# A change to a kernel

A Trainium2 kernel in raw Bass. Each change is traced through the code before it is run; then its result is given, and at the end why.

## The inputs

From the reference program:

~~~python
D_MODEL = 1024
BATCH = 1
SEQ = 1024
DEPTH = 2
DEC_BATCH = 8
DEC_SEQ = 4
PAST_LEN = 4096
PAGE_SIZE = 128
N_MIXERS = 2
HEAD_DIM = 64
A_HEADS = 12
A_KV_HEADS = 4
A_GROUP = A_HEADS // A_KV_HEADS
WINDOW = 128
BLOCK = 128
W_BUF = min(WINDOW, PAST_LEN)
B_WIDTH = 768
B_GROUPS = 4
B_GROUP_DIM = B_WIDTH // B_GROUPS
CHUNK = 128
X_HEADS = 4
X_WIDTH = X_HEADS * HEAD_DIM
N_MEM = 256
D_FF = 2816
CONV_W = 3
N_A = (DEPTH + 1) // 2
N_B = DEPTH // 2
A_Q = A_HEADS * HEAD_DIM
A_KV = A_KV_HEADS * HEAD_DIM
A_IN = A_Q + 2 * A_KV + X_WIDTH
A_OUT = A_Q + X_WIDTH
B_IN = 2 * B_WIDTH + X_WIDTH
B_OUT = B_WIDTH + X_WIDTH
EPS = 1e-6
NEG = -1e30
kernel_name = 'swa_sink_gmlp_chunk_memattn_convffn_step'
~~~

The reference program's inputs, by name, type and shape:

~~~text
x_prompt: float32 [1, 1024, 1024]
x_sample: float32 [8, 4, 1024]
cache_win_k: float32 [1, 8, 128, 4, 64]
cache_win_v: float32 [1, 8, 128, 4, 64]
cache_mem_k: float32 [2, 8, 256, 4, 64]
cache_mem_v: float32 [2, 8, 256, 4, 64]
state_conv: float32 [2, 8, 2, 2816]
mem_prompt: float32 [1, 256, 1024]
norm1_g: float32 [2, 1024]
norm2_g: float32 [2, 1024]
mem_norm_g: float32 [2, 1024]
w_in_a: float32 [1, 1024, 1536]
q_norm_a: float32 [1, 64]
k_norm_a: float32 [1, 64]
sinks_a: float32 [1, 12]
w_out_a: float32 [1, 1024, 1024]
w_in_b: float32 [1, 1024, 1792]
v_norm_b: float32 [1, 768]
w_s_b: float32 [1, 4, 128, 128]
b_s_b: float32 [1, 4, 128]
w_out_b: float32 [1, 1024, 1024]
w_mem_kv: float32 [2, 1024, 512]
xq_norm: float32 [2, 64]
xk_norm: float32 [2, 64]
w_ffn_in: float32 [2, 1024, 5632]
conv_w: float32 [2, 3, 2816]
conv_b: float32 [2, 2816]
w_down: float32 [2, 2816, 1024]
~~~

## The kernel

This version passes the check below. Parts that the changes do not touch are left out, as marked.

~~~python
from contextlib import ExitStack
import concourse.bass as bass
from concourse import mybir
F32 = mybir.dt.float32
F32R = mybir.dt.float32r
ACT = mybir.ActivationFunctionType
ALU = mybir.AluOpType
AX = mybir.AxisListType.X
P = 128
D_MODEL = 1024
KD = D_MODEL // P
SEQ = 1024
DEC_BATCH = 8
DEC_SEQ = 4
TS = DEC_BATCH * DEC_SEQ
T = TS + SEQ
NCH = 3
CH = T // NCH
BLOCK = 128
NB = SEQ // BLOCK
HD = 64
A_KV = 4
N_MEM = 256
D_FF = 2816
NF = D_FF // P
NG = NF // 2
EPS = 1e-6
# ... lines 28 to 34 stand in the diff
R_OUTB = R_INB + IN_B
R_FFN[1] = R_OUTB + OUT_U
S_INA = N_MEMU
S_OUTA = S_INA + IN_A
S_FFN = [S_OUTA + OUT_U, 0]
S_INB = S_FFN[0] + FFN_UNITS
S_OUTB = S_INB + IN_B
S_FFN[1] = S_OUTB + OUT_U
N_STREAM = S_FFN[1] + FFN_UNITS
SEL_ALL = 10
# ... lines 45 to 51 stand in the diff
    return list(range(IN_A)) if layer == 0 else [12, 13, *range(6, 12), *range(6)]
def stat_tiles(layer):
# ... lines 54 to 57 left out
    return [(q // NCH, q % NCH, 1 + q % 5, q - 4 if q >= 5 else None) for q in range(30)]
def spread_b(q):
# ... lines 60 to 69 stand in the diff
        out += [("swa", q, 2 * b) for q in range(6) for b in range(NB // 2)]
    return out
def item(layer, n):
    kind, q, b = item_pairs(layer)[n // 2]
# ... lines 74 to 85 left out
CUT_ORDER = ([6, 7, 0, 1, 2, 3, 4, 5], [0, 1, 2, 3, 4, 5, 6, 7])
# ... lines 87 to 92 left out
def hybrid_step(nc, d, o, slopes):
    ctx = ExitStack()
    with ctx:
        cursor = [(nc.sbuf_base + 31) // 32 * 32]
        def size(shape):
            n = 4
            for s in shape[1:]:
                n *= s
            return (n + 31) // 32 * 32
        def put(name, shape, dt=F32):
            t = nc.alloc_sbuf_tensor_at(name, shape, dt, offset=cursor[0])
            cursor[0] += size(shape)
            return t
        def sem(name):
            return ctx.enter_context(nc.semaphore(name))
        x = put("x", [P, KD, T])
        raw = put("raw", [P, 2, D_MODEL])
        w_hi = put("w_hi", [P, 2, D_MODEL], F32R)
        w_lo = put("w_lo", [P, 2, D_MODEL], F32R)
        ident = put("ident", [P, P])
        sel = put("sel", [P, NSEL, 32])
        gain = put("gain", [P, 6, KD])
        hgain = put("hgain", [P, 6])
        qgain = put("qgain", [P, 3])
        vgain = put("vgain", [P, 6])
        cols = put("cols", [P, 8])
        sink_p = put("sink_p", [P, 12])
        sink_s = put("sink_s", [P, 3])
# ... lines 121 to 128 stand in the diff
        h_hi = put("h_hi", [P, KD, T], F32R)
        h_lo = put("h_lo", [P, KD, T], F32R)
        r_at = cursor[0]
        cursor[0] = h_at
# ... lines 133 to 137 left out
        s_p = put("s_p", [P, 4, N_MEM])
# ... lines 139 to 170 stand in the diff
        bias = put("bias", [P, 2, 2, 256])
        stat = put("stat", [P, 4, 3, 2])
# ... lines 173 to 176 left out
        cursor[0] = r_at + 10 * size([P, T])
        p_t = put("p_t", [P, 2, 2 * 2 * P])
        cursor[0] = keep_at
# ... lines 180 to 185 left out
        cursor[0] = gate_at
        vn_tok = put("vn_tok", [P, 2, 768])
        mixed = put("mixed", [P, 2, 6 * P])
        cursor[0] = gate_at
# ... lines 190 to 192 left out
        cursor[0] = end_b
# ... lines 194 to 196 left out
        cursor[0] = r_at
# ... lines 198 to 204 left out
        assert cursor[0] <= keep_at - size([P, NSEL, P])
        top = nc.sbuf_usable_end // 32 * 32
        cursor[0] = top - (2 * size([P, T]) + size([P, 4, CH]) + 2 * size([P, CH]))
# ... lines 208 to 213 stand in the diff
        rb = put("rb", [P, T])
        assert mix_at + size([P, 2, T]) <= rb_at and gate_at + size([P, 2, T]) <= rb_at
        assert end_a <= top and end_b <= top, (end_a, end_b, top)
        ps = ctx.enter_context(nc.psum_tensor("ps", [P, 8, 512], F32))
        def banks(b, n, width):
# ... lines 219 to 225 stand in the diff
        hi_cut = sem("hi_cut")
        prepped = sem("units_prepared")
# ... lines 228 to 233 stand in the diff
        recip = sem("rstd_written")
        spread = sem("rstd_spread")
        rb_taken = sem("rstd_of_tokens_written")
        h_cut = sem("h_high_parts")
        h_ready = sem("h_low_parts")
        outs = sem("outputs_written")
        state_stored = sem("conv_state_written")
# ... lines 241 to 253 stand in the diff
        for l in range(2):
            names = ("z_sq", "z_stat", "z_root", "z_rstd", "z_spread", "z_normed", "turned", "turned_taken",
# ... lines 256 to 260 left out
            mx.append({n: sem(f"{n}{l}") for n in names if l == 1 or n not in gate_names})
        a_pre, c0_done, conv1, conv_done, silued, c_scaled, g_cut, g_done = (
            [sem(f"{n}{l}") for l in range(2)] for n in
            ("prefix_copied", "conv_started", "conv_tap1", "conv_done", "silu_done", "silu_scaled", "g_high",
             "g_ready"))
# ... lines 266 to 287 stand in the diff
                sp.dma_start(s_k[:, i, :, 0:BLOCK], d["s_k"][:, i]).then_inc(m["caches"], 16)
            sp.dma_start(s_mk[0][:, :, :, :], d["s_mk"][0]).then_inc(m["caches"], 16)
            sp.wait_ge(freed[0], 3 * ((R_INA + IN_A) // 2))
            sp.wait_ge(freed[1], 3 * ((R_INA + IN_A) // 2))
            sp.dma_start(o["win_v_p"], z[:, 10:12, T - BLOCK:T]).then_inc(v_stored, 16)
# ... lines 293 to 307 left out
        def _(pool):
            def low(slot, n, hi, lo):
                pool.wait_ge(hi_cut, n + 1)
                pool.tensor_tensor(lo, raw[:, slot], hi.bitcast(F32), ALU.subtract).then_inc(prepped, 1)
            def low_up(n, slot_n, slot_r):
                low(slot_n, n, w_hi[:, slot_r], w_lo[:, slot_r])
            def low_down(n, slot_n, q):
                low(slot_n, n, d_hi[:, q], d_lo[:, q])
# ... lines 316 to 324 stand in the diff
                with pool.Fori(0, pairs) as i:
# ... lines 326 to 352 left out
            for l in range(2):
# ... lines 354 to 371 left out
                def sample_step(step):
# ... lines 373 to 378 left out
                    if step == "memory norm":
                        pool.wait_ge(m["s_recip"], 3 if l == 0 else 1)
                        v = s_p[:, 3, :]
# ... lines 382 to 387 stand in the diff
                for it, (kind, q, b) in enumerate(item_pairs(l)):
# ... lines 389 to 411 left out
        def _(pe):
            def products(out, hi_w, lo_w, hi_x, lo_x, ks, first=True, last=True, landed=None):
                ins = None
                for n, k in enumerate(ks):
                    if landed is not None:
                        landed(k)
                    a, b = hi_w(k), lo_w(k)
                    pe.matmul(out, a, hi_x(k), start=(first and n == 0), stop=False)
# ... lines 420 to 445 stand in the diff
                mm.then_inc(ssq_sum, 1)
            def norm_spread(w, c):
                pe.wait_ge(recip, w + 1)
                if c == 2:
                    pe.wait_ge(rb_taken, NCH * w + 1)
                pe.matmul(ps[:, 6 + c % 2, 0:CH], sel_t[32 * c:32 * c + 32, SEL_ALL, :], rstd[32 * c:32 * c + 32, :],
                          start=True, stop=True).then_inc(spread, 1)
            def first_units(w, n, r, early=None):
                unit(n, r, 0, w=w)
                norm_stat(w)
                def after(c):
                    if c == 1:
                        norm_spread(w, 0)
                        norm_spread(w, 1)
# ... lines 460 to 484 stand in the diff
                    for t in range(4):
                        mm = pe.matmul(ps[0:32, 7, 0:N_MEM], sel[:, t, :], mk_sq[:, t, :], start=(t == 0),
                                       stop=(t == 3))
                    mm.then_inc(mem_st, 1)
                if u in (3, 4):
                    pe.wait_ge(mem_rs, 2)
                    if u == 4:
                        pe.wait_ge(mem_kn, 2)
                    for t in range(2 * (u - 3), 2 * (u - 3) + 2):
                        pe.matmul(ps[:, 7, (t % 2) * N_MEM:(t % 2 + 1) * N_MEM], sel_t[0:32, t, :], mem_rstd[:, :],
                                  start=True, stop=True).then_inc(mem_bc, 1)
                if u in (5, 6):
                    l = u - 5
                    if u == 5:
                        pe.wait_ge(mem_kn, 4)
                    else:
                        pe.wait_ge(mem_vd, 1)
                    for kc in range(2):
                        for t in range(2):
                            mm = pe.transpose(ps[:, 7, (kc * 2 + t) * P:(kc * 2 + t + 1) * P],
                                              mv_t[:, 2 * l + t, kc * P:(kc + 1) * P], ident[:, :])
                    mm.then_inc(mem_vt, 1)
            def mixer_stats(l, tiles, m, t):
                idx = tiles.index(t)
                pe.wait_ge(m["z_sq"], idx + 1)
                zs = z_sq if l == 0 else z_sq1
                for c in range(NCH):
                    mm = pe.matmul(ps[32 * c:32 * c + 32, 6, 0:CH], sel[:, sel_of(l, t), :],
                                   zs[:, idx % 2, c * CH:(c + 1) * CH], start=(idx == 0),
                                   stop=(idx == len(tiles) - 1), skip_group_check=True)
                mm.then_inc(m["z_stat"], 1)
# ... lines 516 to 699 left out
            for l in range(2):
# ... lines 701 to 724 stand in the diff
                            pe.wait_ge(m["turned_taken"], q - 1)
                        bank = 7 if q % 2 == 0 else 0
                        for b in ([2 * q, 2 * q + 1] if q < 4 else [8]):
                            w, t0 = (BLOCK, TS + b * BLOCK) if b < 8 else (TS, 0)
# ... lines 729 to 796 left out
        @block.scalar
# ... lines 798 to 810 stand in the diff
                    act.wait_ge(*free)
                if turn is not None:
                    act.wait_ge(consts, 16 * NCONST)
                scopy(dst, raw[:, slot]).then_inc(hi_cut, 1)
            def high_up(n, r):
                high_of_unit(n, n % 2, w_hi[:, r % 2], (proj, 3 * (r - 1)) if r >= 2 else None)
            def square(w, e):
                oo, c = e // NCH, e % NCH
                src = x[:, oo, c * CH:(c + 1) * CH]
                if oo == 0:
                    if w >= 1:
                        act.wait_ge(ssq_sum, w)
# ... lines 823 to 883 stand in the diff
                    act.activation(mem_root_t[:, :], ps[0:32, 7, 0:N_MEM], ACT.Sqrt, bias=cols[0:32, 0:1],
                                   scale=1.0 / HD).then_inc(mem_root, 1)
                if u in (5, 6):
                    l = u - 5
                    act.wait_ge(mem_vt, l + 1)
                    scopy(mem_v[:, l, :, :], ps[:, 7, :].rearrange("p (k f) -> p k f", k=2)).then_inc(mem_vd, 1)
                if u == 6:
                    act.wait_ge(mem_kn, 4)
                    act.dma_start(o["mem_k"], mem_k[:, :, :]).then_inc(outs, 16)
                    n_out[0] += 1
# ... lines 894 to 1044 left out
            for l in range(2):
                m = mx[l]
# ... lines 1047 to 1060 stand in the diff
                        act.activation(z[:, t, :], z[:, t, :], ACT.Gelu).then_inc(m["gelud"], 1)
                    if t in tiles:
                        if l == 1 and t < 12:
                            act.wait_ge(m["gelud"], u - 1)
                        if u >= 2:
# ... lines 1066 to 1072 stand in the diff
                                       scale=cols[0:96, 1 + l:2 + l]).then_inc(m["z_root"], 1)
                if l == 0:
                    for q in range(5):
                        act.wait_ge(m["turned"], q + 1)
                        bank = 7 if q % 2 == 0 else 0
# ... lines 1078 to 1131 left out
            for oo in range(KD):
                act.wait_ge(dn_added, 24 * (2 * NG - 1) + 3 * (oo + 1))
                act.dma_start(o["y"][:, oo], x[:, oo]).then_inc(outs, 16)
# ... lines 1135 to 1152 stand in the diff
                STT(out=h_lo[:, k, cs], in0=x[:, k, cs], scalar=gain[:, g_i, k:k + 1], in1=h_hi[:, k, cs].bitcast(F32),
                    op0=ALU.mult, op1=ALU.subtract).then_inc(h_ready, 1)
# ... lines 1155 to 1189 stand in the diff
                    dve.reciprocal(mem_rstd[:, :], mem_root_t[:, :]).then_inc(mem_rs, 1)
# ... lines 1191 to 1197 stand in the diff
                m = mx[l]
# ... lines 1199 to 1437 left out
            for l in range(2):
                m = mx[l]
# ... lines 1440 to 1456 stand in the diff
                            dve.wait_ge(m["z_spread"], q + 1)
                            for t in for_tiles:
                                zz = z[:, t, cs]
                                g_c = vgain[:, t - 6:t - 5] if t < 12 else qgain[:, 2:3]
                                STT(out=zz, in0=zz, scalar=g_c, in1=ps[:, bank, 0:CH], op0=ALU.mult,
                                    op1=ALU.mult).then_inc(m["z_normed"], 1)
# ... lines 1463 to 1471 stand in the diff
                        t, c = q // NCH, q % NCH
                        g_c = qgain[:, 0:1] if t < 6 else hgain[:, 1:2] if t < 8 else qgain[:, 1:2]
                        dve.wait_ge(m["z_spread"], q + 1)
# ... lines 1475 to 1532 left out
    stream = []
# ... lines 1534 to 1552 left out
    tiles = lambda v: v.reshape(-1, P).T
    twice = lambda v: np.concatenate([v, v])
    gain = np.stack([tiles(a[n][l]) for n in ("norm1_g", "norm2_g", "mem_norm_g") for l in range(2)], 1)
    hgain = np.stack([twice(v) for v in (a["q_norm_a"][0], a["k_norm_a"][0], a["xq_norm"][0], a["xq_norm"][1],
                                         a["xk_norm"][0], a["xk_norm"][1])], 1)
# ... lines 1558 to 1561 left out
    cols = np.zeros((P, 8), f4)
# ... lines 1563 to 1568 left out
    sel = np.zeros((P, NSEL, 32), f4)
# ... lines 1570 to 1573 left out
    sel_t = np.tile(sel.transpose(2, 1, 0), (3, 1, 1))
# ... lines 1575 to 1583 left out
    ws = a["w_s_b"][0]
# ... lines 1585 to 1595 left out
        "vgain": tiles(a["v_norm_b"][0]), "cols": cols,
# ... lines 1597 to 1627 left out
    mem = lambda v: np.stack([rows(v[:, 2 * l:2 * l + 2]) for l in range(2)]).reshape(2, 1, N_MEM, 4, HD)
    state = g["state"].transpose(0, 3, 2, 1).reshape(2, 18, D_FF)
    outs = (
        y[TS:].reshape(1, SEQ, D_MODEL), y[:TS].reshape(DEC_BATCH, DEC_SEQ, D_MODEL),
        win(rows(g["win_k_p"])), win(rows(g["win_v_p"])),
        rows(g["chunk_p"]).reshape(1, 1, BLOCK, 768),
        mem(g["mem_k"]), mem(g["mem_v"]),
        state[:, 16:].reshape(2, 1, 2, D_FF),
# ... lines 1636 to 1640 left out
~~~

## The check

Each version is built for the chip and then run in the instruction-level simulator with its race detector on. The run must end, and the outputs must be finite and agree with the reference within bounds. A version can fail by a data race, a semaphore race, a deadlock, NaN or inf, wrong values, a read of memory that it has not written, or a refusal by the build. The simulator fills memory that was never written with NaN and refuses most reads of bytes that still belong to an earlier tile. The race detector takes semaphore waits and drains, with what follows from them, as order. Queue order serves between TensorE's matmuls and transposes, except in the row-tile case below; on another engine it does not order a compute instruction's write after an earlier compute instruction's read, whatever the distance. It also counts as data races, when nothing orders them, two engines on one PSUM bank and 32-partition quadrant, reads included; two matmuls from different row tiles of one tiling mode into one bank and quadrant; and two Pool instructions in which different Q7 cores both read or both write the same 16 partitions, the cores being counted from each operand's start partition. A wait on an engine's compute instruction covers its earlier compute instructions. Most reads of SBUF or PSUM bytes last written under another tensor's name are refused, padding included.

## Change 1, to the kernel above

~~~diff
--- before.py
+++ after.py
@@ -28,7 +28,7 @@
 N_MEMU = 8
 IN_A, IN_B, OUT_U = 12, 14, 8
 FFN_UNITS = 3 * NF
-R_INA = N_MEMU
+R_INA = 0
 R_OUTA = R_INA + IN_A
 R_FFN = [R_OUTA + OUT_U, 0]
 R_INB = R_FFN[0] + 2 * NF
@@ -45,7 +45,6 @@
 ALL_ROW = 20
 NSEL = 11
 N_SSQ = (KD - 1) * NCH
-X_PIECES = [0, 0, 3, 6, 9, 12, 16, 20, 24]
 RING = 4
 KEYS_S = BLOCK + TS
 def unit_tiles(layer):
@@ -60,10 +59,14 @@
     parts = [6 * (i + 1) if i < NCH else 18 + i - NCH + 1 for i in range(9)]
     s_i, for_tiles = (SEL_ALL, list(range(6, 12))) if q < NCH else (q // NCH - 1, [11 + q // NCH])
     return s_i, q % NCH, 6 + q % 2, parts[q - 2] if q >= 2 else None, for_tiles
-def piece(w, e):
-    return (e % NCH, e // NCH) if w == 0 else (e // KD, e % KD)
-def piece_index(w, c, k):
-    return NCH * k + c if w == 0 else KD * c + k
+def piece(e):
+    return e // KD, e % KD
+FRONT = [("in", 0), ("in", 1)]
+for _u in range(2, IN_A):
+    FRONT.append(("in", _u))
+    if _u < 6:
+        FRONT += [("mem", 2 * (_u - 2)), ("mem", 2 * (_u - 2) + 1)]
+FRONT_X = [(0, 0), (1, 0), (0, 1), (1, 1), (0, 2), (1, 2)]
 def item_pairs(layer):
     out = [("mem", p, 2 * b) for p in range(2) for b in range(NB // 2)]
     if layer == 0:
@@ -121,8 +124,16 @@
         nsink_p = put("nsink_p", [P, 12])
         nsink_s = put("nsink_s", [P, 3])
         conv_c = put("conv_c", [P, 2, NF, 4])
+        state_at = cursor[0]
         state_in = put("state_in", [P, NF, 16])
+        state_out_at = cursor[0]
         state_out = put("state_out", [P, NF, 18])
+        state_end = cursor[0]
+        cursor[0] = state_at
+        mem_root_t = put("mem_root_t", [32, N_MEM])
+        cursor[0] = state_out_at
+        mem_rstd = put("mem_rstd", [32, N_MEM])
+        cursor[0] = state_end
         mem_k = put("mem_k", [P, 4, N_MEM])
         mem_v = put("mem_v", [P, 2, 2, 256])
         h_at = cursor[0]
@@ -139,32 +150,35 @@
         sp_pad = put("sp_pad", [P, 5, 256])
         assert cursor[0] <= r_at
         cursor[0] = r_at
-        mem_x = put("mem_x", [P, KD, N_MEM])
-        hm_hi = [put(f"hm_hi{l}", [P, KD, N_MEM], F32R) for l in range(2)]
-        hm_lo = [put(f"hm_lo{l}", [P, KD, N_MEM], F32R) for l in range(2)]
-        Z_OVER_MEM = (cursor[0] - r_at) // size([P, T])
-        mem_ssq = put("mem_ssq", [P, N_MEM])
-        mem_root_t = put("mem_root_t", [32, N_MEM])
-        mem_rstd = put("mem_rstd", [32, N_MEM])
-        mem_rb = put("mem_rb", [P, N_MEM])
-        mk_raw = put("mk_raw", [P, 4, N_MEM])
-        mk_sq = put("mk_sq", [P, 4, N_MEM])
-        mv_t = put("mv_t", [P, 4, N_MEM])
-        mem_end = cursor[0]
-        cursor[0] = r_at
         z = put("z", [P, IN_B, T])
         assert cursor[0] <= r_at + 50688 + 9216
         cursor[0] = r_at + size([P, IN_A, T])
+        v_tok_at = cursor[0]
         v_tok = put("v_tok", [P, NB + 1, 256])
-        assert mem_end <= cursor[0]
         sel_t = put("sel_t", [3 * 32, NSEL, P])
         keep_at = cursor[0]
         nd_p = put("nd_p", [P, 2 * BLOCK])
         nd_s = put("nd_s", [P, KEYS_S])
         mix_at = cursor[0]
         z_sq = put("z_sq", [P, 2, T])
-        cursor[0] = mix_at
-        mem_sq = put("mem_sq", [P, KD, N_MEM])
+        hole_at = cursor[0]
+        mv_t = put("mv_t", [P, 4, N_MEM])
+        mem_rb = put("mem_rb", [P, N_MEM])
+        hole_end = cursor[0]
+        cursor[0] = v_tok_at
+        mem_x = put("mem_x", [P, KD, N_MEM])
+        cursor[0] = r_at
+        x_sq = put("x_sq", [P, KD, T])
+        cursor[0] = r_at + 8 * size([P, T])
+        hm_hi = put("hm_hi", [P, KD, N_MEM], F32R)
+        hm_lo = put("hm_lo", [P, KD, N_MEM], F32R)
+        assert cursor[0] <= r_at + IN_A * size([P, T])
+        cursor[0] = r_at + 6 * size([P, T])
+        mem_sq = put("mem_sq", [P, 2, N_MEM])
+        mem_ssq = put("mem_ssq", [P, N_MEM])
+        assert cursor[0] <= r_at + 7 * size([P, T])
+        cursor[0] = r_at + 7 * size([P, T])
+        mk_sq = put("mk_sq", [P, 4, N_MEM])
         cursor[0] = mix_at
         s_exp = put("s_exp", [P, RING, 2, 258])
         s_raw = put("s_raw", [P, 2, 2, 258])
@@ -208,6 +222,7 @@
         assert cursor[0] >= mix_at, (cursor[0], mix_at)
         ssq = put("ssq", [P, T])
         sq_ring = put("sq_ring", [P, 4, CH])
+        assert hole_at >= mix_at + size([P, 2, T]) and hole_end <= cursor[0]
         root = put("root", [96, CH])
         rstd = put("rstd", [96, CH])
         rb_at = cursor[0]
@@ -219,7 +234,8 @@
             return ps[:, b:b + n, :].rearrange("p b n -> p (b n)")[:, 0:width]
         consts = sem("consts_landed")
         consts2 = sem("sel_t_landed")
-        x_landed = [sem(f"x_landed{j}") for j in range(4)]
+        gain_landed = sem("gain_landed")
+        x_landed = [sem(f"x_landed{j}") for j in range(NCH)]
         mem_landed = sem("mem_landed")
         state_landed = sem("state_landed")
         raw_landed = [sem(f"raw_landed{s}") for s in range(2)]
@@ -228,6 +244,7 @@
         proj = sem("chunks_projected")
         freed = [sem(f"chunks_taken{s}") for s in range(2)]
         squared = sem("squares_written")
+        squared_x = sem("x_squares_written")
         ssq_added = sem("squares_added")
         ssq_sum = sem("square_sums")
         rooted = sem("roots_written")
@@ -241,13 +258,14 @@
         neg = sem("constants_derived")
         v_stored = sem("window_v_stored")
         n_out = [0]
-        mem_sqd, mem_sum, mem_st, mem_root, mem_rs, mem_bc = (sem(f"mem_{n}") for n in
-            ("squared", "summed", "stat", "root", "rstd", "spread"))
+        mem_sqd, mem_add, mem_st, mem_root, mem_rs, mem_bc = (sem(f"mem_{n}") for n in
+            ("squared", "squares_added", "stat", "root", "rstd", "spread"))
         mem_hc, mem_hr = (sem(f"mem_h_{n}") for n in ("high", "ready"))
         mem_rbt, mem_stored = sem("mem_rstd_of_tokens_written"), sem("mem_v_stored")
         mem_kn, mem_vt = sem("mem_k_normed"), sem("mem_v_turned")
         mem_vd = sem("mem_v_taken")
         mem_ksq = sem("mem_k_squared")
+        mem_proj, mem_taken = sem("mem_projected"), sem("mem_projections_taken")
         mx = []
         gate_names = ("gate_in", "masked", "gate_turned", "gate_taken", "gate_mixed", "gate_biased", "gate_mult",
                       "gelud")
@@ -266,22 +284,24 @@
         dn_done, dn_added = sem("down_projected"), sem("down_added")
         zeroed = sem("conv_padding_zeroed")
         st_copied = sem("conv_state_copied")
-        CONST_LOADS = [("ident", ident), ("sel", sel), ("gain", gain), ("hgain", hgain), ("vgain", vgain),
+        CONST_LOADS = [("ident", ident), ("sel", sel), ("hgain", hgain), ("vgain", vgain),
                        ("cols", cols), ("sink_p", sink_p), ("sink_s", sink_s), ("conv_c", conv_c),
                        ("nd_p", nd_p), ("nd_s", nd_s)]
         NCONST = len(CONST_LOADS)
         block = ctx.enter_context(nc.Block())
         @block.sync
         def _(sp):
-            for s in range(2):
-                sp.dma_start(raw[:, s], d["w"][s]).then_inc(raw_landed[s], 16)
+            for n, (kind, q) in enumerate(FRONT):
+                if n >= 2:
+                    sp.wait_ge(prepped, n - 1)
+                sp.dma_start(raw[:, n % 2], d["w"][S_INA + q if kind == "in" else q]).then_inc(raw_landed[n % 2], 16)
             def stream(i0, i1):
                 with sp.Fori(i0, i1) as i:
                     for s in range(2):
                         sp.wait_ge(prepped, 2 * i + s - 1)
                         sp.dma_start(raw[:, s:s + 1], d["w"][bass.ds(2 * i + s, 1)].rearrange("o p n -> p o n")) \
                           .then_inc(raw_landed[s], 16)
-            stream(1, (S_OUTA + 2) // 2)
+            stream(S_OUTA // 2, (S_OUTA + 2) // 2)
             m = mx[0]
             sp.wait_ge(proj, 3 * (R_INA + IN_A))
             for i in range(2):
@@ -316,9 +336,9 @@
             def add_squares(w, parts):
                 for p in parts:
                     c = p % NCH
-                    pool.wait_ge(squared, (N_SSQ + NCH) * w + NCH + p + 1)
+                    pool.wait_ge(squared, (N_SSQ + NCH) * (w - 1) + NCH + p + 1)
                     if p >= NCH:
-                        pool.wait_ge(ssq_added, N_SSQ * w + p - 2)
+                        pool.wait_ge(ssq_added, N_SSQ * (w - 1) + p - 2)
                     ch = ssq[:, c * CH:(c + 1) * CH]
                     pool.tensor_tensor(ch, ch, sq_ring[:, p % 4], ALU.add).then_inc(ssq_added, 1)
             def low_pairs(n0, pairs):
@@ -382,6 +402,7 @@
                         pool.tensor_scalar(v, v, ss[:, 5, 3:4], 1.0, ALU.mult, ALU.mult).then_inc(m["s_normed"], 1)
                 if l == 0:
                     pool.wait_ge(m["z_normed"], 30)
+                    pool.wait_ge(mem_stored, 16)
                     make_bias(0)
                     make_bias(1)
                 pool.memset(sp_pad[:, :, :], 0.0).then_inc(m["ppad_zeroed"], 1)
@@ -420,26 +441,28 @@
                     pe.matmul(out, a, lo_x(k), start=False, stop=False)
                     ins = pe.matmul(out, b, hi_x(k), start=False, stop=(last and n == len(ks) - 1))
                 return ins
-            def unit(n, r, slot, w=None, early=None, after=None, cut=None):
+            def chunk(slot, ws, c, ks, landed):
+                t0 = c * CH
+                products(ps[:, 3 * slot + c, 0:CH],
+                         lambda k: w_hi[:, ws, k * P:(k + 1) * P], lambda k: w_lo[:, ws, k * P:(k + 1) * P],
+                         lambda k: h_hi[:, k, t0:t0 + CH], lambda k: h_lo[:, k, t0:t0 + CH], ks, landed=landed) \
+                    .then_inc(proj, 1)
+            def unit(n, r, slot, w=None, early=None, after=None, cut=None, ws=None):
                 pe.wait_ge(prepped, n + 1)
                 for c in range(NCH):
                     pe.wait_ge(freed[slot], 3 * r + c - 2)
                     if early is not None:
                         early(c)
-                    t0 = c * CH
-                    landed = None if w is None else \
-                        (lambda k: pe.wait_ge(h_ready, KD * NCH * w + piece_index(w, c, k) + 1))
-                    products(ps[:, 3 * slot + c, 0:CH],
-                             lambda k: w_hi[:, slot, k * P:(k + 1) * P], lambda k: w_lo[:, slot, k * P:(k + 1) * P],
-                             lambda k: h_hi[:, k, t0:t0 + CH], lambda k: h_lo[:, k, t0:t0 + CH],
-                             range(KD) if cut is None else CUT_ORDER[cut],
-                             landed=landed if cut is None else
-                             (lambda k: pe.wait_ge(mx[cut]["o_done"], KD * c + CUT_ORDER[cut].index(k) + 1))) \
-                        .then_inc(proj, 1)
+                    if cut is not None:
+                        chunk(slot, slot, c, CUT_ORDER[cut],
+                              lambda k: pe.wait_ge(mx[cut]["o_done"], KD * c + CUT_ORDER[cut].index(k) + 1))
+                    else:
+                        chunk(slot, slot if ws is None else ws, c, range(KD), None if w is None else
+                              (lambda k: pe.wait_ge(h_ready, KD * NCH * w + KD * c + k + 1)))
                     if after is not None:
                         after(c)
             def norm_stat(w):
-                pe.wait_ge(ssq_added, N_SSQ * (w + 1))
+                pe.wait_ge(ssq_added, N_SSQ * w)
                 for c in range(NCH):
                     mm = pe.matmul(ps[32 * c:32 * c + 32, 7, 0:CH], sel[:, SEL_ALL, :], ssq[:, c * CH:(c + 1) * CH],
                                    start=True, stop=True)
@@ -460,25 +483,45 @@
                     if c == 2:
                         norm_spread(w, 2)
                 unit(n + 1, r, 1, early=early, after=after)
-            pe.wait_ge(consts, 16 * NCONST)
-            for r in range(N_MEMU):
-                l, s = r // 4, r % 2
-                pe.wait_ge(prepped, r + 1)
-                if r >= 2:
-                    pe.wait_ge(freed[s], 3 * (r // 2))
+            def x_squares(ks):
+                for k in ks:
+                    pe.wait_ge(squared_x, NCH * (k + 1))
+                    for c in range(NCH):
+                        mm = pe.matmul(ps[32 * c:32 * c + 32, 7, 0:CH], sel[:, SEL_ALL, :],
+                                       x_sq[:, k, c * CH:(c + 1) * CH], start=(k == 0), stop=(k == KD - 1),
+                                       skip_group_check=True)
+                if ks[-1] == KD - 1:
+                    mm.then_inc(ssq_sum, 1)
+            def mem_unit(n, r, u):
+                l, bank = r // 4, 3 * ((u + 1) % 2) + r % 2
+                pe.wait_ge(prepped, n + 1)
+                if r % 2 == 0:
+                    pe.wait_ge(freed[(u + 1) % 2], 3 * ((u + 1) // 2))
                 landed = (lambda k: pe.wait_ge(mem_hr, KD * l + k + 1)) if r % 4 == 0 else None
-                products(ps[:, 3 * s, 0:N_MEM], lambda k: w_hi[:, s, k * P:(k + 1) * P],
-                         lambda k: w_lo[:, s, k * P:(k + 1) * P], lambda k: hm_hi[l][:, k, :],
-                         lambda k: hm_lo[l][:, k, :], range(KD), landed=landed).then_inc(proj, 3)
-                if r == 0:
-                    pe.wait_ge(mem_sum, 1)
-                    pe.matmul(ps[0:32, 6, 0:N_MEM], sel[:, SEL_ALL, :], mem_ssq[:, :], start=True, stop=True) \
-                        .then_inc(mem_st, 1)
-                if r == 1:
-                    pe.wait_ge(mem_rs, 1)
-                    pe.wait_ge(consts2, 16)
-                    pe.matmul(ps[:, 7, 0:N_MEM], sel_t[0:32, SEL_ALL, :], mem_rstd[:, :], start=True, stop=True) \
-                        .then_inc(mem_bc, 1)
+                products(ps[:, bank, 0:N_MEM], lambda k: w_hi[:, n % 2, k * P:(k + 1) * P],
+                         lambda k: w_lo[:, n % 2, k * P:(k + 1) * P], lambda k: hm_hi[:, k, :],
+                         lambda k: hm_lo[:, k, :], range(KD), landed=landed).then_inc(mem_proj, 1)
+            def mem_stat():
+                pe.wait_ge(rb_taken, 3)
+                pe.wait_ge(mem_add, KD - 1)
+                pe.matmul(ps[0:32, 7, 0:N_MEM], sel[:, SEL_ALL, :], mem_ssq[:, :], start=True, stop=True) \
+                    .then_inc(mem_st, 1)
+            def mem_spread():
+                pe.wait_ge(mem_rs, 1)
+                pe.matmul(ps[:, 7, 0:N_MEM], sel_t[0:32, SEL_ALL, :], mem_rstd[:, :], start=True, stop=True) \
+                    .then_inc(mem_bc, 1)
+            def front():
+                for q, (u, c) in enumerate(FRONT_X):
+                    pe.wait_ge(prepped, u + 1)
+                    chunk(u, u, c, range(KD), lambda k: pe.wait_ge(h_ready, KD * c + k + 1))
+                    if q == 3:
+                        pe.wait_ge(consts, 16 * NCONST)
+                        x_squares(range(0, 4))
+                    if q == 4:
+                        x_squares(range(4, 8))
+                pe.wait_ge(consts2, 16)
+                for c in range(NCH):
+                    norm_spread(0, c)
             def memory_step(u):
                 if u == 2:
                     pe.wait_ge(mem_ksq, 4)
@@ -701,24 +744,42 @@
                 m = mx[l]
                 s0, r0, nu = (S_INA, R_INA, IN_A) if l == 0 else (S_INB, R_INB, IN_B)
                 tiles = stat_tiles(l)
-                first_units(2 * l, s0, r0 // 2)
-                for u in range(2, nu):
-                    def after(c):
-                        q = NCH * (u - (IN_B - 3)) + c
-                        s_i, _, bank, need, _ = spread_b(q)
-                        pe.wait_ge(m["z_rstd"], 1)
-                        if need is not None:
-                            pe.wait_ge(m["z_normed"], need)
-                        pe.matmul(ps[:, bank, 0:CH], sel_t[32 * c:32 * c + 32, s_i, :], rstd[32 * c:32 * c + 32, :],
-                                  start=True, stop=True).then_inc(m["z_spread"], 1)
-                    unit(s0 + u, (r0 + u) // 2, u % 2, after=after if l == 1 and u >= IN_B - 3 else None)
-                    if u - 2 < len(tiles):
-                        mixer_stats(l, tiles, m, tiles[u - 2])
-                    if l == 0:
-                        memory_step(u)
+                if l == 0:
+                    front()
+                    for n, (kind, q) in enumerate(FRONT):
+                        if n >= 2 and kind == "in":
+                            def after(c):
+                                if q == 2 and c == 0:
+                                    mem_stat()
+                                if q == 2 and c == 2:
+                                    mem_spread()
+                            def early(c):
+                                if 3 <= q <= 6 and c < 2:
+                                    pe.wait_ge(mem_taken, 2 * (q - 3) + c + 1)
+                            unit(n, q // 2, q % 2, early=early, after=after, ws=n % 2)
+                            if q - 2 < len(tiles):
+                                mixer_stats(l, tiles, m, tiles[q - 2])
+                            memory_step(q - 4)
+                        elif n >= 2:
+                            mem_unit(n, q, 2 + q // 2)
+                else:
+                    first_units(2 * l, s0, r0 // 2)
+                    for u in range(2, nu):
+                        def after(c):
+                            q = NCH * (u - (IN_B - 3)) + c
+                            s_i, _, bank, need, _ = spread_b(q)
+                            pe.wait_ge(m["z_rstd"], 1)
+                            if need is not None:
+                                pe.wait_ge(m["z_normed"], need)
+                            pe.matmul(ps[:, bank, 0:CH], sel_t[32 * c:32 * c + 32, s_i, :],
+                                      rstd[32 * c:32 * c + 32, :], start=True, stop=True).then_inc(m["z_spread"], 1)
+                        unit(s0 + u, (r0 + u) // 2, u % 2, after=after if u >= IN_B - 3 else None)
+                        if u - 2 < len(tiles):
+                            mixer_stats(l, tiles, m, tiles[u - 2])
                 if l == 0:
                     for q in range(5):
                         if q == 0:
+                            pe.wait_ge(mem_vd, 2)
                             pe.wait_ge(freed[0], 3 * ((R_INA + IN_A) // 2))
                             pe.wait_ge(freed[1], 3 * ((R_INA + IN_A) // 2))
                         if q >= 2:
@@ -798,13 +859,14 @@
         def _(act):
             def scopy(out, in_):
                 return act.activation(out, in_, ACT.Copy)
-            act.dma_start(mem_x[:, :, :], d["mem_t"]).then_inc(mem_landed, 16)
+            act.dma_start(gain[:, :, :], d["gain"]).then_inc(gain_landed, 16)
+            for c in range(NCH):
+                act.dma_start(x[:, :, c * CH:(c + 1) * CH], d["x_t"][:, :, c * CH:(c + 1) * CH]) \
+                    .then_inc(x_landed[c], 16)
             for name, t in CONST_LOADS:
                 act.dma_start(t[:], d[name]).then_inc(consts, 16)
+            act.dma_start(mem_x[:, :, :], d["mem_t"]).then_inc(mem_landed, 16)
             act.dma_start(sel_t[:, :, :], d["sel_t"]).then_inc(consts2, 16)
-            def load_x(j):
-                act.dma_start(x[:, 2 * j:2 * j + 2, :], d["x_t"][:, 2 * j:2 * j + 2, :]).then_inc(x_landed[j], 16)
-            load_x(0)
             def high_of_unit(n, slot, dst, free=None, turn=None):
                 act.wait_ge(raw_landed[slot], 16 * (n // 2 + 1 if turn is None else turn))
                 if free is not None:
@@ -823,61 +885,74 @@
                     act.activation(ssq[:, c * CH:(c + 1) * CH], src, ACT.Square).then_inc(squared, 1)
                 else:
                     p = e - NCH
-                    if N_SSQ * w + p >= 4:
-                        need = N_SSQ * w + p - 3 if p >= 4 else N_SSQ * w
+                    if N_SSQ * (w - 1) + p >= 4:
+                        need = N_SSQ * (w - 1) + p - 3 if p >= 4 else N_SSQ * (w - 1)
                         act.wait_ge(ssq_added, need)
                     act.activation(sq_ring[:, p % 4], src, ACT.Square).then_inc(squared, 1)
-            def norm_root(w, n, r):
+            def norm_root(w, n=None, r=None):
                 act.wait_ge(ssq_sum, w + 1)
                 act.wait_ge(outs, 16 * n_out[0])
                 act.activation(root[:, :], ps[0:96, 7, 0:CH], ACT.Sqrt, bias=cols[0:96, 0:1],
                                scale=1.0 / D_MODEL).then_inc(rooted, 1)
-                high_up(n, r)
+                if n is not None:
+                    high_up(n, r)
                 for c in range(NCH):
                     act.wait_ge(spread, NCH * w + c + 1)
                     scopy(rb[:, c * CH:(c + 1) * CH], ps[:, 6 + c % 2, 0:CH]).then_inc(rb_taken, 1)
             def high_of_h(w, e):
-                c, k = piece(w, e)
+                c, k = piece(e)
                 g_i = (0, 2, 1, 3)[w]
                 cs = slice(c * CH, (c + 1) * CH)
                 act.activation(h_hi[:, k, cs], x[:, k, cs], ACT.Copy, scale=gain[:, g_i, k:k + 1]) \
                     .then_inc(h_cut, 1)
-            for n in range(2):
-                high_up(n, n)
-            load_x(1)
-            act.wait_ge(mem_landed, 16)
+            def high_front(n):
+                free = None
+                if n >= 2:
+                    kind, q = FRONT[n - 2]
+                    free = (proj, 5 if q == 0 else 3 * (q + 1)) if kind == "in" else (mem_proj, q + 1)
+                high_of_unit(n, n % 2, w_hi[:, n % 2], free)
+            def high_of_mem(l):
+                act.wait_ge(mem_landed, 16)
+                if l == 1:
+                    act.wait_ge(mem_proj, 4)
+                for k in range(KD):
+                    act.activation(hm_hi[:, k, :], mem_x[:, k, :], ACT.Copy, scale=gain[:, 4 + l, k:k + 1]) \
+                        .then_inc(mem_hc, 1)
+            high_front(0)
+            high_front(1)
+            act.wait_ge(gain_landed, 16)
+            for e in range(KD * NCH):
+                if e % KD == 0:
+                    act.wait_ge(x_landed[e // KD], 16)
+                high_of_h(0, e)
+            for k in range(KD):
+                for c in range(NCH):
+                    cs = slice(c * CH, (c + 1) * CH)
+                    act.activation(x_sq[:, k, cs], x[:, k, cs], ACT.Square).then_inc(squared_x, 1)
+            high_front(2)
+            act.wait_ge(ssq_sum, 1)
+            high_of_mem(0)
             act.wait_ge(consts, 16 * NCONST)
-            for l in range(2):
-                for k in range(KD):
-                    act.activation(hm_hi[l][:, k, :], mem_x[:, k, :], ACT.Copy, scale=gain[:, 4 + l, k:k + 1]) \
-                        .then_inc(mem_hc, 1)
-                if l == 0:
-                    act.activation(mem_sq[:, :, :], mem_x[:, :, :], ACT.Square).then_inc(mem_sqd, 1)
-                    load_x(2)
-            load_x(3)
-            for r in range(N_MEMU):
-                if r == 0:
-                    act.wait_ge(mem_st, 1)
-                    act.activation(mem_root_t[:, :], ps[0:32, 6, 0:N_MEM], ACT.Sqrt, bias=cols[0:32, 0:1],
-                                   scale=1.0 / D_MODEL).then_inc(mem_root, 1)
-                high_up(r + 2, r + 2)
-                if r == 0:
-                    act.wait_ge(mem_bc, 1)
-                    scopy(mem_rb[:, :], ps[:, 7, 0:N_MEM]).then_inc(mem_rbt, 1)
-                for e in range(X_PIECES[r], X_PIECES[r + 1]):
-                    if e % 6 == 0:
-                        act.wait_ge(x_landed[e // 6], 16)
-                    high_of_h(0, e)
-                for e in range(X_PIECES[r], X_PIECES[r + 1]):
-                    square(0, e)
-            act.wait_ge(freed[0], 12)
-            act.wait_ge(freed[1], 12)
-            act.dma_start(o["mem_v"], mv_t[:, :, :]).then_inc(mem_stored, 16)
-            for t in range(4):
-                act.activation(mk_sq[:, t, :], mk_raw[:, t, :], ACT.Square).then_inc(mem_ksq, 1)
-            act.dma_start(o["win_k_s"][:, 0:BLOCK - DEC_SEQ], d["cache_k"][:, DEC_SEQ:BLOCK]).then_inc(outs, 16)
-            act.dma_start(o["win_v_s"][:, 0:BLOCK - DEC_SEQ], d["cache_v"][:, DEC_SEQ:BLOCK]).then_inc(outs, 16)
-            n_out[0] += 2
+            norm_root(0)
+            high_front(3)
+            for k in range(KD):
+                if k >= 3:
+                    act.wait_ge(mem_add, k - 2)
+                act.activation(mem_ssq[:, :] if k == 0 else mem_sq[:, k % 2, :], mem_x[:, k, :], ACT.Square) \
+                    .then_inc(mem_sqd, 1)
+            def mem_part(n, r):
+                if r == 3:
+                    high_of_mem(1)
+                if r == 5:
+                    act.wait_ge(mem_taken, 6)
+                    for t in range(4):
+                        act.activation(mk_sq[:, t, :], mem_k[:, t, :], ACT.Square).then_inc(mem_ksq, 1)
+                if r == 7:
+                    act.wait_ge(mem_taken, 8)
+                    act.dma_start(o["mem_v"], mv_t[:, :, :]).then_inc(mem_stored, 16)
+                    act.dma_start(o["win_k_s"][:, 0:BLOCK - DEC_SEQ], d["cache_k"][:, DEC_SEQ:BLOCK]).then_inc(outs, 16)
+                    act.dma_start(o["win_v_s"][:, 0:BLOCK - DEC_SEQ], d["cache_v"][:, DEC_SEQ:BLOCK]).then_inc(outs, 16)
+                    n_out[0] += 2
             def memory_step(u):
                 if u == 2:
                     act.wait_ge(mem_st, 2)
@@ -1047,14 +1122,29 @@
                 tiles = stat_tiles(l)
                 nu, r0 = (IN_A, R_INA) if l == 0 else (IN_B, R_INB)
                 zs = z_sq if l == 0 else z_sq1
-                norm_root(2 * l, (S_INA, S_INB)[l] + 2, r0 + 2)
                 if l == 1:
+                    norm_root(2, S_INB + 2, r0 + 2)
                     for name, t in (("ws_t", ws_t), ("ws4", ws4), ("bb", bb), ("bb4", bb4)):
                         act.dma_start(t[:, :, :], d[name]).then_inc(m["gate_in"], 16)
-                for u in range(nu):
+                for n, (kind, u) in enumerate(FRONT if l == 0 else [("in", v) for v in range(IN_B)]):
                     r = r0 + u
-                    if u >= 1:
-                        high_up((S_INA, S_INB)[l] + u + 2, r + 2)
+                    if l == 0 and n >= 2:
+                        if u == 2 and kind == "in":
+                            act.wait_ge(mem_st, 1)
+                            act.activation(mem_root_t[:, :], ps[0:32, 7, 0:N_MEM], ACT.Sqrt, bias=cols[0:32, 0:1],
+                                           scale=1.0 / D_MODEL).then_inc(mem_root, 1)
+                        if n + 2 < len(FRONT):
+                            high_front(n + 2)
+                        else:
+                            high_up(S_INA + u + 2, r + 2)
+                        if u == 2 and kind == "in":
+                            act.wait_ge(mem_bc, 1)
+                            scopy(mem_rb[:, :], ps[:, 7, 0:N_MEM]).then_inc(mem_rbt, 1)
+                    if l == 1 and u >= 1:
+                        high_up(S_INB + u + 2, r + 2)
+                    if kind == "mem":
+                        mem_part(n, u)
+                        continue
                     t = unit_tiles(l)[u]
                     act.wait_ge(freed[u % 2], 3 * (r // 2) + 3)
                     if l == 1 and t < 12:
@@ -1066,7 +1156,7 @@
                             act.wait_ge(m["z_stat"], u - 1)
                         act.activation(zs[:, u % 2, :], z[:, t, :], ACT.Square).then_inc(m["z_sq"], 1)
                     if l == 0:
-                        memory_step(u)
+                        memory_step(u - 4)
                     if u == len(tiles) + 1:
                         act.wait_ge(m["z_stat"], len(tiles))
                         act.activation(root[:, :], ps[0:96, 6, 0:CH], ACT.Sqrt, bias=cols[0:96, 0:1],
@@ -1135,18 +1225,13 @@
                 n_out[0] += 1
             act.wait_ge(outs, 16 * n_out[0])
             act.wait_ge(v_stored, 16)
+            act.wait_ge(mem_stored, 16)
             act.wait_ge(state_stored, 32)
         @block.vector
         def _(dve):
             TT, TSC, STT = dve.tensor_tensor, dve.tensor_scalar, dve.scalar_tensor_tensor
-            dve.wait_ge(consts, 16 * NCONST)
-            TSC(nsink_p[:, :], sink_p[:, :], -1.0, None, ALU.mult).then_inc(neg, 1)
-            TSC(nsink_s[:, :], sink_s[:, :], -1.0, None, ALU.mult).then_inc(neg, 1)
-            TSC(qgain[:, 0:1], hgain[:, 0:1], HD ** -0.5, None, ALU.mult).then_inc(neg, 1)
-            TSC(qgain[:, 1:3], hgain[:, 2:4], HD ** -0.5, None, ALU.mult).then_inc(neg, 1)
-            dve.wait_ge(neg, 4)
             def low_of_h(w, e):
-                c, k = piece(w, e)
+                c, k = piece(e)
                 g_i = (0, 2, 1, 3)[w]
                 cs = slice(c * CH, (c + 1) * CH)
                 dve.wait_ge(h_cut, KD * NCH * w + e + 1)
@@ -1155,35 +1240,41 @@
             def norm_rstd(w):
                 dve.wait_ge(rooted, w + 1)
                 dve.reciprocal(rstd[:, :], root[:, :]).then_inc(recip, 1)
-            for l in range(2):
+            def low_of_mem(l):
                 for k in range(KD):
                     dve.wait_ge(mem_hc, KD * l + k + 1)
-                    STT(out=hm_lo[l][:, k, :], in0=mem_x[:, k, :], scalar=gain[:, 4 + l, k:k + 1],
-                        in1=hm_hi[l][:, k, :].bitcast(F32), op0=ALU.mult, op1=ALU.subtract).then_inc(mem_hr, 1)
-                if l == 0:
-                    dve.wait_ge(mem_sqd, 1)
-                    dve.tensor_reduce(mem_ssq[:, :], mem_sq[:, :, :].rearrange("p k t -> p t k"), AX, ALU.add) \
-                        .then_inc(mem_sum, 1)
-            def add_square(p):
-                c = p % NCH
-                dve.wait_ge(squared, NCH + p + 1)
-                if p >= NCH:
-                    dve.wait_ge(ssq_added, p - 2)
-                ch = ssq[:, c * CH:(c + 1) * CH]
-                TT(ch, ch, sq_ring[:, p % 4], ALU.add).then_inc(ssq_added, 1)
-            dve.wait_ge(mem_root, 1)
-            dve.reciprocal(mem_rstd[:, :], mem_root_t[:, :]).then_inc(mem_rs, 1)
-            dve.wait_ge(mem_rbt, 1)
-            for r in range(N_MEMU):
-                l, q = r // 4, r % 4
-                dve.wait_ge(proj, 3 * (r + 1))
-                dst = mk_raw if q < 2 else mv_t
-                TT(dst[:, 2 * l + q % 2, :], ps[:, 3 * (r % 2), 0:N_MEM], mem_rb[:, :], ALU.mult) \
-                    .then_inc(freed[r % 2], 3)
-                for e in range(X_PIECES[r], X_PIECES[r + 1]):
-                    low_of_h(0, e)
-                for e in range(max(NCH, X_PIECES[r]), X_PIECES[r + 1]):
-                    add_square(e - NCH)
+                    STT(out=hm_lo[:, k, :], in0=mem_x[:, k, :], scalar=gain[:, 4 + l, k:k + 1],
+                        in1=hm_hi[:, k, :].bitcast(F32), op0=ALU.mult, op1=ALU.subtract).then_inc(mem_hr, 1)
+            def add_mem_squares():
+                for k in range(1, KD):
+                    dve.wait_ge(mem_sqd, k + 1)
+                    if k >= 2:
+                        dve.wait_ge(mem_add, k - 1)
+                    TT(mem_ssq[:, :], mem_ssq[:, :], mem_sq[:, k % 2, :], ALU.add).then_inc(mem_add, 1)
+            def mem_rstd_of_tokens():
+                dve.wait_ge(mem_root, 1)
+                dve.reciprocal(mem_rstd[:, :], mem_root_t[:, :]).then_inc(mem_rs, 1)
+            def take_mem(r):
+                l, q, u = r // 4, r % 4, 2 + r // 2
+                dve.wait_ge(mem_rbt, 1)
+                dve.wait_ge(mem_proj, r + 1)
+                dst = mem_k if q < 2 else mv_t
+                TT(dst[:, 2 * l + q % 2, :], ps[:, 3 * ((u + 1) % 2) + r % 2, 0:N_MEM], mem_rb[:, :], ALU.mult) \
+                    .then_inc(mem_taken, 1)
+                if r == 3:
+                    low_of_mem(1)
+            dve.wait_ge(gain_landed, 16)
+            for e in range(KD * NCH):
+                if e % KD == 0:
+                    dve.wait_ge(x_landed[e // KD], 16)
+                low_of_h(0, e)
+            dve.wait_ge(mem_landed, 16)
+            low_of_mem(0)
+            dve.wait_ge(consts, 16 * NCONST)
+            TSC(nsink_p[:, :], sink_p[:, :], -1.0, None, ALU.mult).then_inc(neg, 1)
+            TSC(nsink_s[:, :], sink_s[:, :], -1.0, None, ALU.mult).then_inc(neg, 1)
+            TSC(qgain[:, 0:1], hgain[:, 0:1], HD ** -0.5, None, ALU.mult).then_inc(neg, 1)
+            TSC(qgain[:, 1:3], hgain[:, 2:4], HD ** -0.5, None, ALU.mult).then_inc(neg, 1)
             def memory_step(u):
                 if u == 2:
                     dve.wait_ge(mem_root, 2)
@@ -1191,7 +1282,7 @@
                 if u in (3, 4):
                     dve.wait_ge(mem_bc, 2 * (u - 3) + 3)
                     for t in range(2 * (u - 3), 2 * (u - 3) + 2):
-                        STT(out=mem_k[:, t, :], in0=mk_raw[:, t, :], scalar=hgain[:, 4 + t // 2:5 + t // 2],
+                        STT(out=mem_k[:, t, :], in0=mem_k[:, t, :], scalar=hgain[:, 4 + t // 2:5 + t // 2],
                             in1=ps[:, 7, (t % 2) * N_MEM:(t % 2 + 1) * N_MEM], op0=ALU.mult, op1=ALU.mult) \
                             .then_inc(mem_kn, 1)
             def fill(l, pad, tile):
@@ -1440,17 +1531,19 @@
                 tiles = stat_tiles(l)
                 nu, r0 = (IN_A, R_INA) if l == 0 else (IN_B, R_INB)
                 norm_rstd(2 * l)
-                for u in range(nu):
-                    if l == 0 and u == Z_OVER_MEM:
-                        dve.wait_ge(mem_vt, 2)
-                        dve.wait_ge(mem_stored, 16)
+                for n, (kind, u) in enumerate(FRONT if l == 0 else [("in", v) for v in range(IN_B)]):
+                    if kind == "mem":
+                        take_mem(u)
+                        continue
                     for c in range(NCH):
-                        dve.wait_ge(proj, 3 * (r0 + u) + c + 1)
+                        dve.wait_ge(proj, FRONT_X.index((u, c)) + 1 if l == 0 and u < 2 else 3 * (r0 + u) + c + 1)
                         if u == 0:
                             dve.wait_ge(rb_taken, NCH * 2 * l + c + 1)
                         cs = slice(c * CH, (c + 1) * CH)
                         TT(z[:, unit_tiles(l)[u], cs], ps[:, 3 * (u % 2) + c, 0:CH], rb[:, cs], ALU.mult) \
                             .then_inc(freed[u % 2], 1)
+                        if l == 0 and u == 2 and c == 0:
+                            mem_rstd_of_tokens()
                         if l == 1 and u >= IN_B - 3:
                             q = NCH * (u - (IN_B - 3)) + c
                             _, _, bank, _, for_tiles = spread_b(q)
@@ -1463,9 +1556,13 @@
                     if l == 1 and u == IN_B - 4:
                         dve.wait_ge(m["z_root"], 1)
                         dve.reciprocal(rstd[:, :], root[:, :]).then_inc(m["z_rstd"], 1)
+                    if l == 0 and u == 1:
+                        add_mem_squares()
                     if l == 0:
-                        memory_step(u)
+                        memory_step(u - 4)
                 if l == 0:
+                    dve.wait_ge(neg, 4)
+                    dve.wait_ge(mem_stored, 16)
                     dve.wait_ge(m["z_root"], 1)
                     dve.reciprocal(rstd[:, :], root[:, :]).then_inc(m["z_rstd"], 1)
                     for q in range(30):
~~~

### Trace

1. Hunks in order.
- R_INA becomes 0. X_PIECES goes. `piece(e)`, FRONT and FRONT_X arrive.
- Layout: mem_root_t over state_in, mem_rstd over state_out. x_sq, hm_hi/lo, mem_sq, mem_ssq and mk_sq sit over z, mem_x over v_tok, and mv_t and mem_rb in a hole behind z_sq.
- Semaphores: gain_landed, squared_x, mem_add, mem_proj, mem_taken.
- SP loads raw in FRONT order. Pool offsets `squared` and `ssq_added` by w-1, and waits for mem_stored.
- PE: chunk, x_squares, mem_unit, mem_stat, mem_spread, front. ACT: high_front, mem_part. DVE: take_mem, add_mem_squares.
- Memory steps move four units later.

2. Bytes. [P,T] is 4224. x_sq is z tiles 0..7. hm_hi and hm_lo start at 33792 and end at 50176, within 50688. mem_sq (2048) plus mem_ssq (1024) fit tile 6, and mk_sq (4096) fits tile 7. mem_x (8192) is below v_tok's 9216, so sel_t is clear. mem_root_t is 1024 against state_in's 1408; mem_rstd is 1024 against 1584. The hole runs 8448..13568 past mix_at, and an assert keeps it under root. It may cover sq_ring, which w=0 no longer uses.

3. FRONT is in0 in1 in2 m0 m1 in3 m2 m3 in4 m4 m5 in5 m6 m7 in6..in11: 20 entries. The stream then starts at i=10, units 20 and 21, with waits prepped 19 and 20. Load n waits `prepped, n - 1`, so the unit that last used raw[n%2] is finished. S_OUTA = 20 agrees.

4. Do the weight slots free correctly? high_front(2) waits proj 5, and FRONT_X puts (0,2) fifth. high_front(3) waits 6. high_front(4) waits proj 9 for in2, and high_front(5) mem_proj 1. At n=18, `high_up(S_INA + u + 2, r + 2)` is unit 20 with proj 33, meaning in10 is done. Pool's w_lo write follows hi_cut, hence the same wait. Slots hold.

5. Front on PE. Chunks use banks 0,3,1,4,2,5 and wait h_ready 8c+k+1, matching ACT's and DVE's c-major order. After q=3 PE needs squared_x up to 12. ACT writes all squares before its proj-5 wait, so there is no cycle. x_squares writes bank 7 in quadrants 0..2 with one full-height row tile, and each quadrant starts at k=0. ssq_sum reaches 1 on the last product. `consts` precedes the first read of sel.

6. norm_root(0) reads bank 7 after ssq_sum. DVE reaches norm_rstd after low_of_mem(0), whose hm_hi ACT wrote before norm_root. The spreads use banks 6, 7, 6. Bank 7 is safe through recip, and c=2 waits rb_taken 1, so the two row tiles in bank 6 are kept apart. `wait_ge(outs, 0)` is trivially met.

7. Can mem_sq collide with x_sq? ACT passes ssq_sum 1 first, so PE's reads are complete. Slot k%2: k=2 is its first use of slot 0, k=3 waits mem_add 1, which is the k=1 addition. k=7 waits mem_add 5. DVE's last addition waits mem_add 6, and PE waits 7. Each same-engine chain carries a wait.

8. in2 (n=2): freed[0] 1..3 from DVE's unit 0. After c=0, mem_stat waits rb_taken 3 and writes bank 7. ACT at n=2 waits mem_st 1 and writes the root. DVE takes c=0 at proj 7, then waits mem_root and gives mem_rs. ACT's high_front(4) needs proj 9, and PE issues chunk c=2 before mem_spread waits. mem_bc then lets ACT write mem_rb. All advance.

9. Bank sharing of memory units. m0, m1: u=2, banks 3, 4, freed[1] 3. in3 waits mem_taken 1 and 2 before banks 3 and 4. m2, m3: banks 0, 1, freed[0] 6; in4 waits mem_taken 3, 4. m4, m5: banks 3, 4, freed[1] 6. m6, m7: banks 0, 1, freed[0] 9; in6 waits 7, 8. take_mem computes the same banks.

10. Does reusing hm_hi for layer 1 race? ACT waits mem_proj 4. PE had waited mem_hr 8, so DVE's reads of the old hm_hi are covered too. DVE writes hm_lo only after mem_proj 4. m4 waits mem_hr 9..16. ACT at n=7 needs mem_proj 4, and for high_front(9) load 9 behind prepped 8, before writing, so DVE in take_mem(3) is fed.

11. mk_sq: ACT waits mem_taken 6, which includes key tiles r=0,1,4,5. PE reads it in memory_step(2) after in6; z tile 7 is written after proj 22, later in PE order. hm reads end with m7, before z tile 8. The in-place mem_k product waits mem_bc 3, which follows mem_rs 2, mem_root 2, mem_st 2, mem_ksq 4 and mem_taken 6. That gives both the DVE read-after-write and the order against ACT's reads. The second writes of mem_root_t and mem_rstd lie on this chain.

12. Bank 7 in later steps: step 2 follows mem_ksq, after ACT's mem_rb copy. Step 5 waits mem_kn 4, step 6 mem_vd 1, and the turns now wait mem_vd 2. mv_t rows 2, 3 are covered by mem_taken 8 at in6. mixer_stats idx 0 waits z_sq 1. ACT at u=2 waits z_stat 1, after it has issued high_front(4), so PE can pass on; at u=11 idx 9 needs z_sq 10, written at u=9.

13. Who overwrites the hole? Pool's make_bias waits z_normed 30 and mem_stored. DVE waits mem_stored before any z_normed, and PE's transposes precede the z spreads. v_tok over mem_x is written after turned, and PE had consumed mem_hr 16 by then. Left-out consumers of z_normed are not checked.

14. Squares of w=1: square waits ssq_sum 1, `squared` and `ssq_added` restart at 0, and norm_stat waits 21. ACT, Pool and PE agree. The `neg` wait moved ahead of qgain's first use. gain is waited for on both readers. Proj, freed and R_ values shift together.

15. The state_in load is left out. It is not among the printed early DMAs; if it follows SP's `proj, 3 * (R_INA + IN_A)`, all mem_root_t use is finished. That stays the unseen risk, with the semaphore total, up by three.

16. Weighing: no fault was found in the printed lines. The riskiest access is the layer-1 overwrite of hm_hi, closed by `act.wait_ge(mem_proj, 4)`. The hole comes next, closed by the mem_stored waits. The forecast is a pass.

Verdict before the run: it passes the check (chance of passing: 83 in 100).

### Result

The version passed the check.

## Why change 1 passed

A near version failed with a data race:

~~~text
RaceCondition: Single-core race (core 0)
WRITE(bias_97) without proper synchronization with prior op READ(mv_t_86) that updates mem_v_stored to 16, but this WRITE only waited on mem_v_stored >= 0. The prior op is SDMA packets on HWDGE queue of Activation (qActDynamicHW) engines 0,1,2,3,4,5,6,7,8,9,10,11,12,13,14,15 (#16 on engine 0).
Prior Instruction I-8858 : ACT DMACopy wait:S[mem_projections_taken]>=8 out=[dt.float32@out_mem_v_set:[[1024, 128], [1, 1024]]] in=[dt.float32@mv_t_86_set:[[1024, 128], [1, 1024]]] queue=qActDynamicHW mode=Copy oob_is_err=True cce_op=AluOpType.bypass single_packet=False ant_dge_precooked=True  update:S[mem_v_stored]+=16
[cut]
~~~

From that version to this one:

~~~diff
--- before.py
+++ after.py
@@ -403,4 +403,5 @@
                 if l == 0:
                     pool.wait_ge(m["z_normed"], 30)
+                    pool.wait_ge(mem_stored, 16)
                     make_bias(0)
                     make_bias(1)
@@ -1562,4 +1563,5 @@
                 if l == 0:
                     dve.wait_ge(neg, 4)
+                    dve.wait_ge(mem_stored, 16)
                     dve.wait_ge(m["z_root"], 1)
                     dve.reciprocal(rstd[:, :], root[:, :]).then_inc(m["z_rstd"], 1)
~~~

The easiest place to break is the hole behind `z_sq`. `mv_t` now shares its bytes with mixer buffers laid out from `mix_at`, `bias` among them. ACT sends it out with `act.dma_start(o["mem_v"], mv_t[:, :, :]).then_inc(mem_stored, 16)` after `mem_taken` 8.

That wait orders only the DMA's start. The Trainium skill's page on DMA says the data movement is complete only at the full semaphore count, and the checker takes waits as order.

The near version lacked both new waits. Its message names `WRITE(bias_97)` against `READ(mv_t_86)`, with the write waiting only on `mem_v_stored >= 0`; the read is I-8858. The writer's engine is cut off; likely it is Pool's `make_bias`. There `z_normed` 30 ordered the compute work, but nothing on that path waited for the DMA.

Now `pool.wait_ge(mem_stored, 16)` stands directly before `make_bias(0)`. DVE's equal wait precedes every layer-0 `z_normed`, so waiters on those norms inherit the order. Which of the two alone would suffice: not run.

In the old kernel `mv_t` lay over `v_tok` and the last two tiles of `z`, and DVE's `mem_stored` wait at `Z_OVER_MEM` protected it; this change removes that wait. ACT's wait at the kernel's end cannot protect `bias`.

On a chip. No chip run of this version is shown, and a pass in the simulator leaves that open.

The trace in hindsight. The forecast was right. Step 13 decided it: it asked who overwrites the hole and quoted both `mem_stored` guards. Step 16 ranked `hm_hi` first and the hole second; the near run shows that the hole's hazard is real.

Recounted: 8448 + 4096 + 1024 = 13568; 33792 + 16384 = 50176; 20 FRONT entries; `mem_hr` 9..16 for m4; three more semaphores.

Step 13 left the omitted `z_normed` consumers unchecked, step 15 the omitted `state_in` load and the semaphore limit, and step 12's ten statistics tiles rest on an omitted body. The pass settles these doubts for the checker.

To carry over. When a buffer that an outgoing DMA reads is moved under other tensors, list the first writers of its new bytes and check that each is ordered after the DMA's full completion count, not merely after the compute that fed or consumed it.
